# A change to a kernel

A Trainium2 kernel in Tile for eight cores. Each change is traced through the code before it is run; then its result is given, and at the end why.

## The inputs

From the reference program:

~~~python
D_MODEL = 1024
BATCH = 1
SEQ = 256
DEPTH = 2
EPS = 1e-6
ROPE_THETA = 10000.0
BLOCK = 128
MLA_HEADS = 4
MLA_Q_RANK = 256
MLA_KV_RANK = 128
MLA_NOPE = 128
MLA_ROPE = 64
MLA_V = 128
MLA_QK = MLA_NOPE + MLA_ROPE
MLA_WIDTH = MLA_HEADS * MLA_V
SWA_HEADS = 8
SWA_KV_HEADS = 2
SWA_HEAD_DIM = 64
WINDOW = 128
SWA_WIDTH = SWA_HEADS * SWA_HEAD_DIM
MIX_WIDTH = MLA_WIDTH + SWA_WIDTH
IN_SPLITS = (MLA_Q_RANK, MLA_KV_RANK, MLA_ROPE,
             SWA_HEADS * SWA_HEAD_DIM, SWA_KV_HEADS * SWA_HEAD_DIM, SWA_KV_HEADS * SWA_HEAD_DIM)
IN_COLS = sum(IN_SPLITS)
D_FF = 2816
kernel_name = "hybrid_mla_swa_sink_macaron"
_drawn_inputs = setup_float32
def setup_float32(seed: int = 0) -> dict:
    key = jax.random.key(0)
    ks = iter(jax.random.split(key, 32))
    def w(shape, fan_in):
        return jax.random.normal(next(ks), shape, jnp.float32) * (fan_in ** -0.5)
    def gain(shape):
        return 1.0 + 0.02 * jax.random.normal(next(ks), shape, jnp.float32)
    L = DEPTH
    return {
        "x": jax.random.normal(next(ks), (BATCH, SEQ, D_MODEL), jnp.float32),
        "ffn1_norm": gain((L, D_MODEL)),
        "ffn1_w_gate": w((L, D_MODEL, D_FF), D_MODEL),
        "ffn1_w_up": w((L, D_MODEL, D_FF), D_MODEL),
        "ffn1_w_down": w((L, D_FF, D_MODEL), D_FF),
        "mix_norm": gain((L, D_MODEL)),
        "w_in": w((L, D_MODEL, IN_COLS), D_MODEL),
        "mla_q_a_norm": gain((L, MLA_Q_RANK)),
        "mla_w_q_b": w((L, MLA_Q_RANK, MLA_HEADS * MLA_QK), MLA_Q_RANK),
        "mla_kv_a_norm": gain((L, MLA_KV_RANK)),
        "mla_w_kv_b": w((L, MLA_KV_RANK, MLA_HEADS * (MLA_NOPE + MLA_V)), MLA_KV_RANK),
        "mla_q_norm": gain((L, MLA_QK)),
        "mla_k_norm": gain((L, MLA_QK)),
        "swa_q_norm": gain((L, SWA_HEAD_DIM)),
        "swa_k_norm": gain((L, SWA_HEAD_DIM)),
        "swa_sinks": 0.5 * jax.random.normal(next(ks), (L, SWA_HEADS), jnp.float32),
        "mla_out_norm": gain((L, MLA_WIDTH)),
        "swa_out_norm": gain((L, SWA_WIDTH)),
        "w_o": w((L, MIX_WIDTH, D_MODEL), MIX_WIDTH),
        "ffn2_norm": gain((L, D_MODEL)),
        "ffn2_w_gate": w((L, D_MODEL, D_FF), D_MODEL),
        "ffn2_w_up": w((L, D_MODEL, D_FF), D_MODEL),
        "ffn2_w_down": w((L, D_FF, D_MODEL), D_FF),
    }
def setup_float32(seed=0):
    import zlib
    import numpy as np
    out = dict(_drawn_inputs(seed))
    spreads = {}
    factors = {'ffn1_norm': 4.358,
     'mla_q_a_norm': 6.119,
     'mla_kv_a_norm': 3.104,
     'mla_q_norm': 6.181,
     'mla_k_norm': 6.209,
     'swa_q_norm': 6.41,
     'swa_k_norm': 6.016,
     'swa_sinks': 30.481,
     'mla_out_norm': 11.49,
     'swa_out_norm': 11.419,
     'ffn2_norm': 7.879}
    for name, (base, spread) in spreads.items():
        noise = np.random.default_rng([zlib.crc32(name.encode()), seed]).standard_normal(out[name].shape)
        drawn = base * np.exp(spread * noise) if base else spread * noise
        out[name] = __import__('jax').numpy.asarray(drawn.astype(out[name].dtype))
    for name, factor in factors.items():
        out[name] = (out[name] * factor).astype(out[name].dtype)
    return out
def setup_inputs():
    return {k: jnp.asarray(v).astype(jnp.bfloat16) for k, v in setup_float32(0).items()}
~~~

## The kernel

This version passes the check below.

~~~python
import numpy as np
import ml_dtypes
from concourse import mybir
import concourse.bass as bass
BF = mybir.dt.bfloat16
F16 = mybir.dt.float16
F32 = mybir.dt.float32
ALU = mybir.AluOpType
ACTF = mybir.ActivationFunctionType
AXX = mybir.AxisListType.X
CORES = ("core_a", "core_b", "hbm")
EPS = 1e-6
FT = (128, 128, 96)
WARM = 0.55
LAT = None
def input_shard_spec():
    return {
        "ffn1_w_gate": (None, None, CORES),
        "ffn1_w_up": (None, None, CORES),
        "ffn1_w_down": (None, CORES, None),
        "ffn2_w_gate": (None, None, CORES),
        "ffn2_w_up": (None, None, CORES),
        "ffn2_w_down": (None, CORES, None),
        "mla_w_q_b": (None, None, ("core_a", "core_b")),
        "mla_w_kv_b": (None, None, ("core_a", "core_b")),
        "swa_sinks": (None, CORES),
    }
def _consts():
    p = np.arange(128)
    ident = np.eye(128, dtype=np.float32)
    neg = np.float32(-1e30)
    prev = np.where(p[None, :] > p[:, None], 0.0, neg)
    diag = np.where(p[None, :] <= p[:, None], 0.0, neg)
    fold = np.zeros((128, 128), np.float32)
    for i in range(64):
        for a in (i, i + 64):
            for b in (i, i + 64):
                fold[a, b] = 1.0
    blk = np.zeros((128, 128), np.float32)
    blk[:64, :64] = 1.0
    blk[64:, 64:] = 1.0
    cb = np.concatenate([ident, prev, diag, fold, blk], 1).astype(ml_dtypes.bfloat16)
    pos = np.arange(256, dtype=np.float32)
    inv = (1.0 / (np.float32(10000.0) ** (np.arange(0, 64, 2, dtype=np.float32) / 64))).astype(np.float32)
    ang = (pos[:, None] * inv[None, :]).astype(np.float32)
    cos, sin = np.cos(ang).T, np.sin(ang).T
    trig = np.concatenate([cos, cos, -sin, sin], 0).astype(np.float32)
    return cb, np.ascontiguousarray(trig)
def kernel(tc, ins, outs):
    nc = tc.nc
    out = outs[0]
    V, S, T, G = nc.vector, nc.scalar, nc.tensor, nc.gpsimd
    cb_np, trig_np = _consts()
    cb_d = nc.inline_tensor(cb_np, name="cst_bf")
    trig_d = nc.inline_tensor(trig_np, name="cst_trig")
    pid = nc.sync.partition_id()
    S.preload_act_table_set("natural_log_exp_and_others")
    with (
        tc.sbuf_pool(name="w", bufs=1) as wp,
        tc.sbuf_pool(name="wk", bufs=2) as wk,
        tc.psum_pool(name="pa", bufs=4) as pa,
        tc.psum_pool(name="ps", bufs=3) as ps,
        tc.psum_pool(name="pw", bufs=1) as pw,
    ):
        NR = 72
        rows = wp.tile([NR, 128], BF, name="rows")
        V.memset(rows[:], 0.0)
        xt = [wp.tile([128, 1024], BF, name=f"xt{b}") for b in range(2)]
        cb = wp.tile([128, 640], BF, name="cb")
        rows0 = wp.tile([8, 128], BF, name="rows0")
        nc.scalar.dma_start(out=rows0[:], in_=ins["ffn1_norm"][0].rearrange("(a p) -> a p", p=128))
        nc.sync.dma_start(out=xt[0][:], in_=ins["x"][0, 0:128, :])
        nc.sync.dma_start(out=cb[:, 0:128], in_=cb_d[:, 0:128])
        ident, maskp, foldm, blkm = cb[:, 0:128], cb[:, 128:384], cb[:, 384:512], cb[:, 512:640]
        rows2 = wp.tile([16, 128], BF, name="rows2")
        sk = wp.tile([1, 2], BF, name="sk")
        trig = wp.tile([128, 256], F32, name="trig")
        def load_rows():
            def ld(r, n, ap, c0=0, c1=128):
                nc.sync.dma_start(out=rows[r:r + n, c0:c1], in_=ap)
            ld(0, 16, ins["ffn1_norm"][:, :].rearrange("l (a p) -> (l a) p", p=128))
            ld(16, 16, ins["mix_norm"][:, :].rearrange("l (a p) -> (l a) p", p=128))
            ld(32, 16, ins["ffn2_norm"][:, :].rearrange("l (a p) -> (l a) p", p=128))
            ld(48, 4, ins["mla_q_a_norm"][:, :].rearrange("l (a p) -> (l a) p", p=128))
            ld(52, 2, ins["mla_kv_a_norm"][:, :])
            ld(54, 2, ins["mla_q_norm"][:, 0:128])
            ld(56, 2, ins["mla_k_norm"][:, 0:128])
            for r0, nm, o in ((64, "mla_q_norm", 128), (66, "mla_k_norm", 128), (68, "swa_q_norm", 0), (70, "swa_k_norm", 0)):
                ld(r0, 2, ins[nm][:, o:o + 64], 0, 64)
            V.tensor_copy(rows[64:72, 64:96], rows[64:72, 32:64])
            V.tensor_copy(rows[64:72, 96:128], rows[64:72, 0:32])
            nc.sync.dma_start(out=trig[:], in_=trig_d[:, :])
            nc.sync.dma_start(out=rows2[:, 0:64], in_=ins["mla_out_norm"][:, :].rearrange("l (a p) -> (l a) p", p=64))
            nc.sync.dma_start(out=rows2[:, 64:128], in_=ins["swa_out_norm"][:, :].rearrange("l (a p) -> (l a) p", p=64))
            nc.sync.dma_start(out=sk[:], in_=ins["swa_sinks"][:, :].rearrange("l o -> o l"))
        xo = wp.tile([32, 1024], BF, name="xo")
        WG, WU, WD = {}, {}, {}
        pending, posts = [], []
        def soon(fn, now):
            if now:
                fn()
            else:
                posts.append(fn)
        def run_posts():
            while posts:
                posts.pop(0)()
        def fetch(behind=None, us=2.6):
            while pending and us >= pending[0][0]:
                t, fn, _ = pending.pop(0)
                us -= t
                d = fn()
                if behind is not None:
                    tc.add_manual_dep(
                        d.ins, behind.ins.name,
                        mybir.DependencyInfo(mybir.DependencyClass.Sync, mybir.DependencyReason.DATA),
                        reason="weights queue behind the exchange")
        def need(key):
            while any(p[2] == key for p in pending):
                fetch(None, pending[0][0])
        def piece(key, us, out_, in_, post=None):
            def go():
                d = nc.sync.dma_start(out=out_, in_=in_)
                if post is not None:
                    soon(post, key[0] == 0)
                return d
            pending.append((us, go, key))
        def load_ffn(l, w, first=False):
            nm = f"ffn{w}"
            for D, k in ((WG, "gate"), (WU, "up")):
                t = wp.tile([128, 8, 384], BF, name=f"W{k}{l}{w}", tag=f"W{k}", bufs=2)
                soon(lambda t=t: G.memset(t[:, :, 352:384], 0.0), l == 0)
                src = ins[f"{nm}_w_{k}"][l].rearrange("(a p) f -> p a f", p=128)
                D[l, w] = t
                if first:
                    nc.sync.dma_start(out=t[:, :, 0:352], in_=src)
                    if k == "gate":
                        nc.sync.dma_start(out=xt[1][:], in_=ins["x"][0, 128:256, :])
                        nc.sync.dma_start(out=cb[:, 128:640], in_=cb_d[:, 128:640])
                else:
                    for a in (0, 4):
                        piece((l, w), 1.1, t[:, a:a + 4, 0:352], src[:, a:a + 4])
            t = wp.tile([128, 3, 1024], BF, name=f"Wd{l}{w}", tag="Wd", bufs=2)
            src = ins[f"{nm}_w_down"][l]
            if first:
                nc.sync.dma_start(out=t[:, 0:2, :], in_=src[0:256, :].rearrange("(a p) d -> p a d", p=128))
                nc.sync.dma_start(out=t[0:96, 2, :], in_=src[256:352, :])
            else:
                for a in range(3):
                    P = FT[a]
                    piece((l, w), 0.8, t[0:P, a, :], src[128 * a:128 * a + P, :])
            WD[l, w] = t
        WIN, WQB, WKV, WO = {}, {}, {}, {}
        def load_mix(l):
            q = wp.tile([128, 2, 256], BF, name=f"WQB{l}")
            kv = wp.tile([128, 192], BF, name=f"WKV{l}")
            WQB[l], WKV[l] = q, kv
            if l == 0:
                WQB[l] = wp.tile([128, 2, 256], F32, name="WQB32")
                WKV[l] = wp.tile([128, 192], F32, name="WKV32")
            def qpost():
                G.tensor_copy(q[:, :, 192:224], q[:, :, 160:192])
                G.tensor_copy(q[:, :, 224:256], q[:, :, 128:160])
                if l == 0:
                    G.tensor_copy(WQB[l][:], q[:])
            def kvpost():
                if l == 0:
                    G.tensor_copy(WKV[l][:], kv[:])
            w = wp.tile([128, 8, 832], BF, name=f"WIN{l}", tag="WIN")
            src = ins["w_in"][l].rearrange("(a p) f -> p a f", p=128)
            def swap(o):
                def go():
                    G.tensor_copy(w[:, :, o + 64:o + 96], w[:, :, o + 32:o + 64])
                    G.tensor_copy(w[:, :, o + 96:o + 128], w[:, :, o:o + 32])
                return go
            piece((l, 'm'), 0.73, w[:, :, 448:512], src[:, :, bass.ds(pid * 64 + 448, 64)], swap(448))
            piece((l, 'm'), 0.73, w[:, :, 576:640], src[:, :, bass.ds((pid // 4) * 64 + 960, 64)], swap(576))
            piece((l, 'm'), 0.73, w[:, :, 704:768], src[:, :, 384:448], swap(704))
            for a in (0, 4):
                piece((l, 'm'), 1.2, w[:, a:a + 4, 0:384], src[:, a:a + 4, 0:384])
            piece((l, 'm'), 0.73, w[:, :, 384:448], src[:, :, bass.ds((pid // 4) * 64 + 1088, 64)])
            piece((l, 'm'), 0.55, q[:, :, 0:192], ins["mla_w_q_b"][l].rearrange("(a p) f -> p a f", p=128), qpost)
            piece((l, 'm'), 0.18, kv[:, 0:128], ins["mla_w_kv_b"][l][:, 0:128])
            piece((l, 'm'), 0.09, kv[:, 128:192], ins["mla_w_kv_b"][l][:, bass.ds((pid % 2) * 64 + 128, 64)], kvpost)
            WIN[l] = w
            o = wp.tile([128, 8, 1024], BF, name=f"WO{l}", tag="WO")
            for r in (0, 4):
                for b in (0, 1):
                    piece((l, 'o'), 1.57, o[64 * b:64 * b + 64, r:r + 4], ins["w_o"][l][512 * b:512 * b + 512, :].rearrange("(r p) d -> p r d", p=64)[:, r:r + 4])
            WO[l] = o
        load_ffn(0, 1, True)
        for h in range(2):
            nc.sync.dma_start(out=xo[16 * h:16 * h + 16, :], in_=ins["x"][0, bass.ds(pid * 16 + 128 * h, 16), :])
        load_rows()
        load_mix(0)
        load_ffn(0, 2)
        fetch(None, 10.0)
        def const(nm, dt, val=None, src=None):
            t = wp.tile([128, 128], dt, name=nm)
            if src is None:
                V.memset(t[:], val)
            else:
                V.tensor_copy(t[:], src)
            return t[:]
        ones = const("ones", BF, 1.0)
        ones16 = const("ones16", F16, 1.0)
        halves16 = const("halves16", F16, 0.5)
        epst = wp.tile([128, 1], F32, name="epst")
        V.memset(epst[:], EPS)
        def rsq(o, i, scale=1.0, bias=None):
            if bias is None:
                S.activation(o, i, ACTF.Ln, scale=scale)
            else:
                S.activation(o, i, ACTF.Ln, scale=scale, bias=bias)
            S.activation(o, o, ACTF.Exp, scale=-0.5)
        SQ = 1.0 / 16
        SS = 256.0
        warm = pw.tile([128, 256], F32, name="warm")
        wsrc = wp.tile([128, 256], BF, name="wsrc")
        V.memset(wsrc[:], 1.0)
        def keep_warm(n):
            for _ in range(n):
                T.matmul(warm[:], ones, wsrc[:], start=True, stop=True)
        keep_warm(17)
        g0ps = ps.tile([128, 8], BF, name="g0ps", tag="s")
        T.transpose(g0ps[:], rows0[:], ident[0:8, 0:8])
        gc0 = wp.tile([128, 8], F32, name="gc0")
        V.tensor_copy(gc0[:], g0ps[:])
        def bc(ap, n):
            return ap.unsqueeze(2).to_broadcast([128, ap.shape[1], n])
        XT, R0 = {}, {}
        def prelude(b):
            tp = pa.tile([128, 8, 128], BF, name="tp", tag="a")
            for dt in range(8):
                T.transpose(tp[:, dt, :], xt[b][:, 128 * dt:128 * dt + 128], ident)
            X0 = wp.tile([128, 2, 8, 128], BF, name=f"XT{b}")
            xg0 = wk.tile([128, 8, 128], F32, name="xg0", tag="big", bufs=1)
            for c in (slice(0, 4), slice(4, 8)):
                V.tensor_tensor(xg0[:, c], tp[:, c], bc(gc0[:, c], 128), ALU.mult)
                S.activation(X0[:, 0, c], xg0[:, c], ACTF.Copy)
                V.tensor_tensor(X0[:, 1, c], xg0[:, c], X0[:, 0, c], ALU.subtract)
            sq = wk.tile([128, 8, 128], BF, name="sq0", tag="Y")
            S.activation(sq[:], tp[:], ACTF.Square)
            XT[b] = X0
            return sq
        def prelude_r(b, sq):
            mp = ps.tile([128, 128], F32, name="mp0", tag="s")
            for dt in range(8):
                T.matmul(mp[:], ones, sq[:, dt, :], start=(dt == 0), stop=(dt == 7))
            r0 = wp.tile([128, 128], F32, name=f"r0_{b}")
            rsq(r0[:], mp[:], 1.0 / 1024, epst[:])
            R0[b] = r0
        X = {}
        gc = wp.tile([128, NR], F32, name="gc")
        gout = wp.tile([128, 16], F32, name="gout")
        sink = wp.tile([128, 2], F32, name="sink")
        nsink = wp.tile([128, 2], F32, name="nsink")
        gqk = wp.tile([128, 2], F32, name="gqk")
        ident16 = wp.tile([128, 128], F16, name="ident16")[:]
        blk16 = wp.tile([128, 128], F16, name="blk16")[:]
        fold = {0: wp.tile([128, 128], F32, name="fold32")[:], 1: wp.tile([128, 128], F16, name="fold16")[:]}
        def prelude2():
            for t, c in ((ident16, ident), (blk16, blkm), (fold[0], foldm), (fold[1], foldm)):
                V.tensor_copy(t, c)
            gps = ps.tile([128, NR], BF, name="gps", tag="s")
            T.transpose(gps[:], rows[:], ident[0:NR, 0:NR])
            V.tensor_copy(gc[:], gps[:])
            xop = ps.tile([128, 8, 32], BF, name="xop", tag="s")
            for dt in range(8):
                T.transpose(xop[:, dt, :], xo[:, 128 * dt:128 * dt + 128], ident[0:32, 0:32])
            for h in range(2):
                X[h] = wp.tile([128, 8, 16], F32, name=f"X0_{h}")
                V.tensor_copy(X[h][:], xop[:, :, 16 * h:16 * h + 16])
            g2ps = ps.tile([128, 16], BF, name="g2ps", tag="s")
            T.transpose(g2ps[:], rows2[:], ident[0:16, 0:16])
            V.tensor_copy(gout[:], g2ps[:])
            skp = ps.tile([128, 2], F32, name="skp", tag="s")
            T.matmul(skp[:], ones[0:1, :], sk[:], start=True, stop=True)
            V.tensor_copy(sink[:], skp[:])
            V.tensor_scalar(nsink[:], sink[:], -1.0, None, ALU.mult)
            V.scalar_tensor_tensor(gqk[:], gc[:, 54:56], 192.0 ** -0.5, gc[:, 56:58], ALU.mult, ALU.mult)
        TR, TQ = {}, {}
        def tables(l, V, hs=(0, 1)):
            if l not in TR:
                TR[l] = wp.tile([128, 2, 3, 128], F32, name=f"TR{l}", tag="TR")
                TQ[l] = wp.tile([128, 2, 2, 128], F32, name=f"TQ{l}", tag="TQ")
            tr, tq = TR[l], TQ[l]
            for h in hs:
                tg = trig[:, 128 * h:128 * h + 128]
                V.tensor_scalar(tr[:, h, 0, :], tg, gc[:, 68 + l:69 + l], 0.125, ALU.mult, ALU.mult)
                V.tensor_scalar(tr[:, h, 1, :], tg, gc[:, 70 + l:71 + l], None, ALU.mult)
                V.tensor_scalar(tr[:, h, 2, :], tg, gc[:, 66 + l:67 + l], None, ALU.mult)
                V.tensor_copy(tq[:, h, 0, :], gqk[:, l:l + 1].to_broadcast([128, 128]))
                V.tensor_scalar(tq[:, h, 1, :], tg, gc[:, 64 + l:65 + l], 192.0 ** -0.5, ALU.mult, ALU.mult)
        stages = [(l, s) for l in range(2) for s in ("f1", "mx", "f2")]
        RS, AGX = {}, {}
        for (l, s) in stages:
            for h in range(2):
                k = (l, s, h)
                RS[k] = wp.tile([128, 8, 16 if s == "mx" else 128], F32 if (l, s) == (0, "f1") else F16, name=f"RS{l}{s}{h}")
                if (l, s) == stages[-1]:
                    AGX[k] = wp.tile([128, 1024], BF, name=f"AGX{l}{s}{h}")
                else:
                    AGX[k] = wp.tile([128, 8, 1, 8, 16], F16, name=f"AGX{l}{s}{h}")
        shared = [t[:] for d in (RS, AGX) for t in d.values()]
        with tc.collective(replica_groups=[list(range(8))], shared_outs=shared, sems=24) as cc:
            sems = iter(cc.sems)
            def a2a(dst, src):
                sem = next(sems)
                cc.remote_dma_broadcast_einops(dst, src, remote_sem=sem, rearrange="R p S f -> S p R f")
                cc.wait_inc(sem, 16, acquire=[dst])
            def ag(dst, src, pat="R p f -> S p R f"):
                sem = next(sems)
                cc.remote_dma_broadcast_einops(dst, src, remote_sem=sem, repeat=pat)
                cc.wait_inc(sem, 16, acquire=[dst])
            def ffn_up(l, w, h, xins, rB):
                if (l, w) != (0, 1):
                    need((l, w))
                bulk[h] = True
                g = pa.tile([128, 384], F32, name="g", tag="a")
                u = pa.tile([128, 384], F32, name="u", tag="a")
                nq = len(xins(0))
                def up(dst, W):
                    for t in range(3):
                        for dt in range(8):
                            xs = xins(dt)
                            for j, xx in enumerate(xs):
                                T.matmul(dst[:, 128 * t:128 * t + 128], W[:, dt, 128 * t:128 * t + 128], xx,
                                         start=(dt == 0 and j == 0), stop=(dt == 7 and j == len(xs) - 1))
                        if t < 2:
                            yield (0.53 * nq, 0.0)
                yield from up(g, WG[l, w])
                yield (0.53 * nq, 0.0)
                if rB is None and (l, w) == (0, 1):
                    prelude_r(h, SQ0[h])
                    rB = R0[h][:]
                r3 = None if rB is None else rB.unsqueeze(1).to_broadcast([128, 3, 128])
                def v3(t):
                    return t[:].rearrange("p (t n) -> p t n", t=3)
                gs = wk.tile([128, 384], F32, name="gs")
                th = wk.tile([128, 384], F32, name="th")
                if rB is not None:
                    V.tensor_tensor(v3(gs), v3(g), r3, ALU.mult)
                    S.activation(th[:], gs[:], ACTF.Exp, scale=-1.0)
                else:
                    S.activation(th[:], g[:], ACTF.Exp, scale=-1.0)
                    V.tensor_scalar(gs[:], g[:], 1.0 / 16, None, ALU.mult)
                V.tensor_scalar(th[:], th[:], 1e18, None, ALU.min)
                yield from up(u, WU[l, w])
                S.activation(th[:], th[:], ACTF.Ln, bias=1.0)
                S.activation(th[:], th[:], ACTF.Exp, scale=-1.0)
                bulk[h] = False
                yield (0.53 * nq, 0.2)
                V.tensor_tensor(gs[:], gs[:], u[:], ALU.mult)
                if rB is not None:
                    V.tensor_tensor(v3(gs), v3(gs), r3, ALU.mult)
                    V.tensor_tensor(gs[:], gs[:], th[:], ALU.mult)
                    a = [wk.tile([128, 384], BF, name=f"ahl{j}") for j in range(2)]
                    S.activation(a[0][:], gs[:], ACTF.Copy)
                    V.tensor_tensor(a[1][:], gs[:], a[0][:], ALU.subtract)
                    yield (0.0, 2.8)
                    return a
                a = wk.tile([128, 384], F16, name="a")
                V.tensor_tensor(a[:], gs[:], th[:], ALU.mult)
                yield (0.0, 1.4)
                return [a]
            def ffn_down(l, w, h, aa):
                first = (l, w) == (0, 1)
                Y = wk.tile([128, 8, 8, 16], F32 if first else F16, name="Y1" if first else "Y", tag="big" if first else "Y", bufs=1 if first else 2)
                for half in range(2):
                    for j in range(4):
                        if j % 2 == 0:
                            d = ps.tile([128, 2, 128], F32, name="d", tag="s")
                        dt = 4 * half + j
                        for t in range(3):
                            P = FT[t]
                            for q, a in enumerate(aa):
                                T.matmul(d[:, j % 2, :], WD[l, w][0:P, t, 128 * dt:128 * dt + 128], a[0:P, 128 * t:128 * t + 128],
                                         start=(t == 0 and q == 0), stop=(t == 2 and q == len(aa) - 1))
                        if j % 2:
                            yield (0.4 * len(aa), 0.0)
                            ov = Y[:, :, 4 * half + j - 1:4 * half + j + 1, :].rearrange("p s d j -> p d s j")
                            iv = d[:].rearrange("p d (s j) -> p d s j", j=16)
                            if j == 1 or first:
                                last = S.activation(ov, iv, ACTF.Copy)
                            else:
                                last = V.tensor_copy(ov, iv)
                a2a(RS[l, f"f{w}", h][:], Y[:].rearrange("p s d j -> p s (d j)"))
                fetch(last)
            def ffn_sum(l, w, h):
                r = RS[l, f"f{w}", h]
                if (l, w) == (0, 1):
                    p = wk.tile([128, 128], F32, name="psum1", bufs=1)
                    V.tensor_reduce(p[:], r[:].rearrange("p r f -> p f r"), AXX, ALU.add)
                    yield (0.0, 1.2)
                    return p
                p = ps.tile([128, 128], F32, name="sum", tag="s")
                for R in range(8):
                    T.matmul(p[:], ident16, r[:, R, :], start=(R == 0), stop=(R == 7))
                yield (0.53, 0.1)
                return p
            def resid(k, p, c, gcol):
                l, s, h = k
                pv = p[:].rearrange("p (d j) -> p d j", j=16)
                if gcol is None:
                    xs = wk.tile([128, 8, 16], BF, name="xs")
                    V.scalar_tensor_tensor(xs[:], pv, c, X[h][:], ALU.mult, ALU.add)
                    tp = pa.tile([16, 8, 128], BF, name="tpo", tag="a")
                    for dt in range(8):
                        T.transpose(tp[:, dt, :], xs[:, dt, :], ident)
                    ob = wk.tile([16, 8, 128], BF, name="ob", tag="Y")
                    S.activation(ob[:, 0:4, :], tp[:, 0:4, :], ACTF.Copy)
                    V.tensor_copy(ob[:, 4:8, :], tp[:, 4:8, :])
                    ag(AGX[k][:], ob[:].rearrange("p a n -> p (a n)"), "R j f -> S (R j) f")
                    nc.sync.dma_start(out=out[0, 128 * h:128 * h + 128, :], in_=AGX[k][:])
                    return
                xn = wk.tile([128, 8, 16], F32, name=f"xn{h}")
                V.scalar_tensor_tensor(xn[:], pv, c, X[h][:], ALU.mult, ALU.add)
                X[h] = xn
                sq = wk.tile([128, 8, 16], BF, name="sq")
                S.activation(sq[:], xn[:], ACTF.Square)
                xg = wk.tile([128, 8, 16], F32, name="xg")
                V.tensor_tensor(xg[:], xn[:], bc(gc[:, gcol:gcol + 8], 16), ALU.mult)
                yield (0.0, 1.0 if s == "mx" else 1.5)
                mp = ps.tile([128, 16], F32, name="mp", tag="s")
                for dt in range(8):
                    T.matmul(mp[:], ones, sq[:, dt, :], start=(dt == 0), stop=(dt == 7))
                yield (0.2, 0.1)
                r = wk.tile([128, 16], F32, name="r")
                rsq(r[:], mp[:], 1.0 / 1024, epst[:])
                rb = r[:].unsqueeze(1).to_broadcast([128, 8, 16])
                hs = wk.tile([128, 8, 16], F16, name="hs")
                last = V.tensor_tensor(hs[:], xg[:], rb, ALU.mult)
                ag(AGX[k][:].rearrange("p r q d j -> p r (q d j)"), hs[:].rearrange("p d j -> p (d j)"))
                fetch(last, 1.2 if (l, s) == (0, "f1") else 2.6)
            KN, KR, KS, VM, VS = {}, {}, {}, {}, {}
            for l in range(2):
                D = F32 if l == 0 else F16
                KN[l] = wp.tile([128, 256], D, name=f"KN{l}")
                KR[l] = wp.tile([128, 256], D, name=f"KR{l}")
                KS[l] = wp.tile([128, 256], D, name=f"KS{l}")
                for h in range(2):
                    VM[l, h] = wp.tile([128, 64], F16, name=f"VM{l}{h}")
                    VS[l, h] = wp.tile([128, 64], F16, name=f"VS{l}{h}")
            def mix_attn(l, h):
                D = F32 if l == 0 else F16
                sx = str(l)
                xg = AGX[l, "f1", h]
                nx = 1
                W = WIN[l]
                hs = slice(128 * h, 128 * h + 128)
                def proj(dst, o):
                    for dt in range(8):
                        for q in range(nx):
                            T.matmul(dst, W[:, dt, o:o + 128], xg[:, :, q, dt, :], start=(dt == 0 and q == 0), stop=(dt == 7 and q == nx - 1))
                c1 = 0.53 * nx
                need((l, "m"))
                bulk[h] = True
                a0 = pa.tile([128, 384], F32, name="a0", tag="a")
                a1 = pa.tile([128, 512], F32, name="a1p", tag="a")
                for i, o in ((2, 256), (0, 0), (1, 128)):
                    proj(a0[:, 128 * i:128 * i + 128], o)
                    yield (c1, 0.0)
                sqc = wk.tile([128, 384], F16, name="sqc")
                S.activation(sqc[:], a0[:], ACTF.Square, scale=SQ)
                cq = wk.tile([128, 2, 128], D, name="cq" + sx, tag="cq")
                V.tensor_scalar(cq[:, 0, :], a0[:, 0:128], gc[:, 48 + 2 * l:49 + 2 * l], None, ALU.mult)
                V.tensor_scalar(cq[:, 1, :], a0[:, 128:256], gc[:, 49 + 2 * l:50 + 2 * l], None, ALU.mult)
                proj(a1[:, 0:128], 448)
                yield (c1, 0.0)
                s2 = ps.tile([128, 256], F32, name="s2", tag="s")
                T.matmul(s2[:, 128:256], ones16, sqc[:, 256:384], start=True, stop=True)
                for i in range(2):
                    T.matmul(s2[:, 0:128], ones16, sqc[:, 128 * i:128 * i + 128], start=(i == 0), stop=(i == 1))
                ru = wk.tile([128, 128], F32, name="ru")
                rsq(ru[:], s2[:, 128:256], SS / 128, epst[:])
                tq = wk.tile([128, 128], F32, name="tq")
                V.tensor_scalar(tq[:], s2[:, 0:128], EPS / 256, EPS * EPS / SS, ALU.mult, ALU.add)
                proj(a1[:, 128:256], 576)
                yield (c1 + 0.2, 0.0)
                ckv = wk.tile([128, 128], D, name="ckv" + sx, tag="ckv")
                V.scalar_tensor_tensor(ckv[:], a0[:, 256:384], gc[:, 52 + l:53 + l], ru[:], ALU.mult, ALU.mult)
                b0 = pa.tile([128, 448], F32, name="b0", tag="a")
                for i in range(2):
                    for k in range(2):
                        T.matmul(b0[:, 128 * i:128 * i + 128], WQB[l][:, k, 128 * i:128 * i + 128], cq[:, k, :], start=(k == 0), stop=(k == 1))
                yield (0.3 if l else 1.05, 0.5)
                sq2 = wk.tile([128, 384], F16, name="sq2")
                S.activation(sq2[:, 0:256], b0[:, 0:256], ACTF.Square, scale=SQ)
                qt = wk.tile([128, 2, 128], F32, name="qt")
                V.tensor_tensor(qt[:].rearrange("p a n -> p (a n)"), b0[:, 0:256], TQ[l][:, h].rearrange("p a n -> p (a n)"), ALU.mult)
                proj(a1[:, 256:384], 704)
                T.matmul(b0[:, 256:384], WKV[l][:, 0:128], ckv[:], start=True, stop=True)
                T.matmul(b0[:, 384:448], ckv[:], WKV[l][:, 128:192], start=True, stop=True)
                yield (c1 + (0.15 if l else 0.5), 0.4)
                sqs = wk.tile([128, 384], F16, name="sqs")
                S.activation(sqs[:], a1[:, 0:384], ACTF.Square, scale=SQ)
                S.activation(sq2[:, 256:384], b0[:, 256:384], ACTF.Square, scale=SQ)
                rp = wk.tile([128, 384], D, name="rp" + sx, tag="rp")
                V.tensor_tensor(rp[:], a1[:, 0:384], TR[l][:, h].rearrange("p a n -> p (a n)"), ALU.mult)
                s3 = ps.tile([128, 512], F32, name="s3", tag="s")
                T.matmul(s3[:, 0:128], ones16, sq2[:, 0:128], start=True, stop=False)
                T.matmul(s3[:, 0:128], halves16, sq2[:, 128:256], start=False, stop=True)
                proj(a1[:, 384:512], 384)
                bulk[h] = False
                yield (c1 + 0.13, 0.2)
                rq_ = wk.tile([128, 128], F32, name="rq_")
                V.scalar_tensor_tensor(rq_[:], s3[:, 0:128], 1.0 / 192, tq[:], ALU.mult, ALU.add)
                T.matmul(s3[:, 256:512], halves16, sqs[:, 0:256], start=True, stop=True)
                T.matmul(s3[:, 128:256], ones16, sq2[:, 256:384], start=True, stop=False)
                T.matmul(s3[:, 128:256], halves16, sqs[:, 256:384], start=False, stop=True)
                fo = ps.tile([128, 256], F32, name="fo", tag="s")
                T.matmul(fo[:], fold[l], rp[:, 128:384], start=True, stop=True)
                rqk = wk.tile([128, 384], F32, name="rqk")
                rsq(rq_[:], rq_[:], SS)
                S.activation(rqk[:, 0:128], s3[:, 128:256], ACTF.Ln, scale=SS / 192, bias=epst[:])
                S.activation(rqk[:, 128:384], s3[:, 256:512], ACTF.Ln, scale=SS / 64, bias=epst[:])
                S.activation(rqk[:], rqk[:], ACTF.Exp, scale=-0.5)
                S.activation(VM[l, h][:], b0[:, 384:448], ACTF.Copy)
                vt = wk.tile([64, 128], F16, name="vt")
                V.tensor_copy(vt[:], a1[0:64, 384:512])
                qf = wk.tile([128, 2, 128], D, name="qf" + sx, tag="qf")
                V.tensor_tensor(qf[:], qt[:], rq_[:].unsqueeze(1).to_broadcast([128, 2, 128]), ALU.mult)
                V.tensor_tensor(KN[l][:, hs], b0[:, 256:384], rqk[:, 0:128], ALU.mult)
                V.tensor_tensor(KR[l][:, hs], fo[:, 128:256], rqk[:, 0:128], ALU.mult)
                qsw = wk.tile([128, 128], D, name="qsw" + sx, tag="qsw")
                G.tensor_tensor(qsw[:], rp[:, 0:128], rqk[:, 128:256], ALU.mult)
                V.tensor_tensor(KS[l][:, hs], fo[:, 0:128], rqk[:, 256:384], ALU.mult)
                yield (0.4 if l else 0.8, 2.6)
                nk = 128 * (h + 1)
                sc = pa.tile([128, 2, 256], F32, name="sc", tag="a")
                T.matmul(sc[:, 0, 0:nk], qf[:, 0, :], KN[l][:, 0:nk], start=True, stop=False)
                T.matmul(sc[:, 0, 0:nk], qf[:, 1, :], KR[l][:, 0:nk], start=False, stop=False)
                T.matmul(sc[:, 0, nk - 128:nk], ident, maskp[:, 128:256], start=False, stop=True)
                T.matmul(sc[:, 1, 0:nk], qsw[:], KS[l][:, 0:nk], start=True, stop=False)
                T.matmul(sc[:, 1, 0:nk], ident, maskp[:, 256 - nk:256], start=False, stop=True)
                vtp = ps.tile([128, 64], F16, name="vtp", tag="s")
                T.transpose(vtp[:], vt[:], ident16[0:64, 0:64])
                yield (0.35 * (h + 1) if l else 0.9 * (h + 1), 0.2)
                nm = wk.tile([128, 2], F32, name="nm")
                V.tensor_reduce(nm[:], sc[:, :, 0:nk], AXX, ALU.max, negate=True)
                V.tensor_tensor(nm[:, 1:2], nm[:, 1:2], nsink[:, l:l + 1], ALU.min)
                V.tensor_copy(VS[l, h][:], vtp[:])
                p = wk.tile([128, 2, 256], F16, name="p")
                sm = wk.tile([128, 3], F32, name="sm")
                S.activation(p[:, 0, 0:nk], sc[:, 0, 0:nk], ACTF.Exp, bias=nm[:, 0:1], accum_out=sm[:, 0:1])
                S.activation(p[:, 1, 0:nk], sc[:, 1, 0:nk], ACTF.Exp, bias=nm[:, 1:2], accum_out=sm[:, 1:2])
                S.activation(sm[:, 2:3], sink[:, l:l + 1], ACTF.Exp, bias=nm[:, 1:2])
                V.tensor_tensor(sm[:, 1:2], sm[:, 1:2], sm[:, 2:3], ALU.add)
                rs = wk.tile([128, 2], F32, name="rs")
                V.reciprocal(rs[:], sm[:, 0:2])
                for i in range(2):
                    V.tensor_scalar(p[:, i, 0:nk], p[:, i, 0:nk], rs[:, i:i + 1], None, ALU.mult)
                yield (0.0, 2.8)
                pt = ps.tile([128, 2, 2, 128], F16, name="pt", tag="s")
                for i in range(2):
                    for kb in range(h + 1):
                        T.transpose(pt[:, i, kb, :], p[:, i, 128 * kb:128 * kb + 128], ident16)
                pT = wk.tile([128, 2, 2, 128], F16, name="pT")
                S.activation(pT[:, 0, 0:h + 1], pt[:, 0, 0:h + 1], ACTF.Copy)
                V.tensor_copy(pT[:, 1, 0:h + 1], pt[:, 1, 0:h + 1])
                yield (0.27 * (h + 1), 0.85)
                av = ps.tile([128, 128], F32, name="av", tag="s")
                for i, VV in ((0, VM), (1, VS)):
                    for kb in range(h + 1):
                        T.matmul(av[64 * i:64 * i + 64, :], VV[l, kb][:], pT[:, i, kb, :], start=(kb == 0), stop=(kb == h))
                o = wk.tile([128, 8, 16], F16, name="o")
                last = S.activation(o[:].rearrange("p r j -> p (r j)"), av[:], ACTF.Copy)
                a2a(RS[l, "mx", h][:], o[:])
                fetch(last, 3.2)
                if l == 0:
                    run_posts()
                yield (0.27 * (h + 1), 3.0)
            def mix_out(l, h):
                need((l, "o"))
                r = RS[l, "mx", h]
                sq = wk.tile([128, 8, 16], F16, name="sqo")
                S.activation(sq[:], r[:], ACTF.Square, scale=SQ)
                og = wk.tile([128, 8, 16], F32, name="og", tag="xg")
                V.tensor_tensor(og[:], r[:], bc(gout[:, 8 * l:8 * l + 8], 16), ALU.mult)
                so = ps.tile([128, 16], F32, name="so", tag="s")
                for R in range(8):
                    T.matmul(so[:], blk16, sq[:, R, :], start=(R == 0), stop=(R == 7))
                ro = wk.tile([128, 16], F32, name="ro")
                rsq(ro[:], so[:], SS / 512, epst[:])
                yield (0.3, 0.87)
                mixed = wk.tile([128, 8, 16], F16, name="mixed")
                V.tensor_tensor(mixed[:], og[:], ro[:].unsqueeze(1).to_broadcast([128, 8, 16]), ALU.mult)
                po = ps.tile([128, 128], F32, name="po", tag="s")
                for dt in range(8):
                    for R in range(8):
                        T.matmul(po[:, 16 * dt:16 * dt + 16], WO[l][:, R, 128 * dt:128 * dt + 128], mixed[:, R, :], start=(R == 0), stop=(R == 7))
                    if dt == 3:
                        yield (1.0, 0.3)
                yield (1.0, 0.2)
                return po
            def ffn_in(l, w, h):
                if (l, w) == (0, 1):
                    return (lambda dt: [XT[h][:, 0, dt, :], XT[h][:, 1, dt, :]]), None
                t = AGX[(l, "mx", h) if w == 2 else (l - 1, "f2", h)]
                return (lambda dt: [t[:, :, 0, dt, :]]), None
            SQ0 = {}
            bulk = [False, False]
            downs = [0]
            def chain(h):
                SQ0[h] = prelude(h)
                yield (0.9, 2.0)
                for l in range(2):
                    xin, rB = ffn_in(l, 1, h)
                    a = yield from ffn_up(l, 1, h, xin, rB)
                    yield from ffn_down(l, 1, h, a)
                    downs[0] += 1
                    if downs[0] == 1:
                        prelude2()
                        tables(0, G)
                    elif downs[0] == 3:
                        run_posts()
                    if (l, h) == (0, 1):
                        load_ffn(1, 1)
                    yield (0.0, 4.6) if l == 0 else (0.0, 3.1)
                    p = yield from ffn_sum(l, 1, h)
                    yield from resid((l, "f1", h), p, 0.5 if l == 0 else 8.0, 16 + 8 * l)
                    yield (0.0, 4.0 if l == 0 else 3.2)
                    yield from mix_attn(l, h)
                    p = yield from mix_out(l, h)
                    yield from resid((l, "mx", h), p, 1.0, 32 + 8 * l)
                    if (l, h) == (0, 1):
                        load_mix(1)
                    yield (0.0, 3.3)
                    xin, rB = ffn_in(l, 2, h)
                    a = yield from ffn_up(l, 2, h, xin, rB)
                    if l == 0 and h == 1:
                        tables(1, V, (0,))
                    yield from ffn_down(l, 2, h, a)
                    if l == 0 and h == 1:
                        load_ffn(1, 2)
                        tables(1, V, (1,))
                    yield (0.0, 3.3)
                    p = yield from ffn_sum(l, 2, h)
                    yield from resid((l, "f2", h), p, 8.0, 8 if l == 0 else None)
                    yield (0.0, 3.3)
            gens, ready, pe = [chain(0), chain(1)], [0.0, 3.0], 0.0
            live, step = [True, True], [0, 0]
            E = mybir.EngineType
            with tc.manual_schedule(engines={E.PE, E.Pool}):
                while any(live):
                    h = min((i for i in range(2) if live[i]), key=lambda i: (max(ready[i], pe), bulk[i], i))
                    gap = ready[h] - pe
                    if gap > 0.4:
                        keep_warm(int(gap * WARM / 0.133))
                    try:
                        c = next(gens[h])
                    except StopIteration:
                        live[h] = False
                        continue
                    lat = LAT[h][step[h]] if LAT else c[1]
                    step[h] += 1
                    if c[0]:
                        pe = max(pe, ready[h]) + c[0]
                        ready[h] = pe + lat
                    else:
                        ready[h] += lat
~~~

## The check

Each version is built for the chip and then run in the instruction-level simulator with its race detector on. The run must end, and the outputs must be finite and agree with the reference within bounds. A version can fail by a data race, a semaphore race, a deadlock, NaN or inf, wrong values, a read of memory that it has not written, or a refusal by the build. The simulator fills memory that was never written with NaN and refuses most reads of bytes that still belong to an earlier tile. Tile gives a tile its slot at its first write; tiles of one tag take their slots in the order in which the code first writes them, while other ready work may be reordered; a deadlock over slots is found when the kernel is built.

## Change 1, to the kernel above

~~~diff
--- before.py
+++ after.py
@@ -315,6 +315,7 @@
             def ffn_up(l, w, h, xins, rB):
                 if (l, w) != (0, 1):
                     need((l, w))
+                    run_posts()
                 bulk[h] = True
                 g = pa.tile([128, 384], F32, name="g", tag="a")
                 u = pa.tile([128, 384], F32, name="u", tag="a")
@@ -380,8 +381,8 @@
                             yield (0.4 * len(aa), 0.0)
                             ov = Y[:, :, 4 * half + j - 1:4 * half + j + 1, :].rearrange("p s d j -> p d s j")
                             iv = d[:].rearrange("p d (s j) -> p d s j", j=16)
-                            if j == 1 or first:
-                                last = S.activation(ov, iv, ACTF.Copy)
+                            if j == 1:
+                                S.activation(ov, iv, ACTF.Copy)
                             else:
                                 last = V.tensor_copy(ov, iv)
                 a2a(RS[l, f"f{w}", h][:], Y[:].rearrange("p s d j -> p s (d j)"))
@@ -431,7 +432,7 @@
                 hs = wk.tile([128, 8, 16], F16, name="hs")
                 last = V.tensor_tensor(hs[:], xg[:], rb, ALU.mult)
                 ag(AGX[k][:].rearrange("p r q d j -> p r (q d j)"), hs[:].rearrange("p d j -> p (d j)"))
-                fetch(last, 1.2 if (l, s) == (0, "f1") else 2.6)
+                fetch(last, 2.6 if s == "mx" else 1.2)
             KN, KR, KS, VM, VS = {}, {}, {}, {}, {}
             for l in range(2):
                 D = F32 if l == 0 else F16
@@ -454,6 +455,7 @@
                             T.matmul(dst, W[:, dt, o:o + 128], xg[:, :, q, dt, :], start=(dt == 0 and q == 0), stop=(dt == 7 and q == nx - 1))
                 c1 = 0.53 * nx
                 need((l, "m"))
+                run_posts()
                 bulk[h] = True
                 a0 = pa.tile([128, 384], F32, name="a0", tag="a")
                 a1 = pa.tile([128, 512], F32, name="a1p", tag="a")
~~~

### Trace

1. The hunks, in order.
- `ffn_up`: adds `run_posts()` after `need((l, w))` for every call except (0,1). This moves Pool memsets and copies on WG/WU (tags Wgate, Wup, `bufs=2`), WIN (one slot), WQB and WKV.
- `ffn_down`: for `first`, j=3 evacuates `d` with `V.tensor_copy` where ScalarE did it. `last` is now bound only on j=3. Touches `d` (pool `ps`, tag "s") and `Y1` (F32, tag "big").
- `resid`: the fetch budget falls from 2.6 to 1.2 for (1,f1) and (0,f2); (0,f1) and "mx" keep theirs.
- `mix_attn`: adds `run_posts()` after `need((l, "m"))`.

2. Is `last` always bound at `fetch(last)`? j runs 0..3 in each half, and `if j % 2:` selects j=1 and j=3. j=1 takes ScalarE without binding; j=3 binds VectorE. The final value is the half 1, j=3 copy. For non-first calls that was already the final value. For the first call it moves from a ScalarE to a VectorE instruction. Bound on every path.

3. Is the new VectorE copy legal? `iv` is one F32 PSUM input, [128,2,8,16]; `ov` is F32 SBUF of the same shape. The Trainium skill's PSUM page lets VectorE read PSUM and gives collisions by bank and quadrant. The j=1 and j=3 copies use different `d` tiles, because a new one is made at j=0 and j=2. Each is a tile written by PE and read by one engine, so Tile orders the copy after the t=2 matmul. `Y1` gets dt pairs (0,1), (2,3), (4,5), (6,7): all 8 written, by two engines to disjoint bytes, before the a2a reads `Y[:]`. The values are plain F32 copies either way.

4. Could `Y1` in the one-slot tag "big" deadlock? Its order is xg0 and Y1 per chain, and Y1's first write is still the half 0, j=1 ScalarE copy. The VectorE copies come later into the same tile, and the release of the preceding holder rests on earlier code. No cycle appears.

5. Can an early post run before its data? `piece` issues `d = nc.sync.dma_start(...)` and only then calls `soon(post, key[0] == 0)`. For l=0 the post runs at once. For l=1 it enters `posts` after its DMA is in the program, so `swap(448)` reads w[:, :, 480:512] with a tracked write behind it. The memset posts read nothing. Source before copy is kept.

6. Does the smaller budget leave something unfetched? The m1 pieces are 0.73 ×3, 1.2 ×2, 0.73, 0.55, 0.18, 0.09, queued behind the (1,1) pieces (4×1.1 + 3×0.8 = 6.8). With 1.2, each f2 `resid` of l=0 issues at most one 1.1 or 1.2 piece, or smaller ones up to the total. Some m1 pieces may still be pending at `downs[0] == 3`, whose `run_posts()` would miss their swaps. `need((1, "m"))` drains them in `mix_attn(1,0)`: each `fetch(None, pending[0][0])` meets `us >= pending[0][0]` with equality, so it always pops one. The added `run_posts()` follows before any `proj`. Columns 512:576, 640:704, 768:832 and WQB 192:256 are therefore written ahead of their readers. The hunk supplies what the budget cut would otherwise miss.

7. The same for FFN weights: the pad memset of 352:384 is posted at `load_ffn(1,1)` and `load_ffn(1,2)`. It is run at the latest by `run_posts()` in `ffn_up(1,1,·)` or `ffn_up(1,2,·)`, before the t=2 matmuls that read columns 256:384. Closed.

8. Can a post now claim a slot whose old readers come later in Pool or PE order? This is the deadlock question, since PE and Pool keep written order.
- W(1,1) takes W(0,1)'s slot; `load_ffn(1,1)` runs after `ffn_down(0,1,1)`, and chain 0 leads (`ready` 0.0 against 3.0).
- WIN1 takes WIN0's slot; `load_mix(1)` follows chain 1's layer 0 `mix_out` and `resid`, so chain 1's `proj` calls are written, and the leading chain 0's earlier still.
- W(1,2) takes W(0,2)'s slot; `load_ffn(1,2)` follows `ffn_down(0,2,1)`.

Each release comes from code already written, unless chain 0 falls a whole phase behind, which the picker `max(ready[i], pe)` makes unlikely.

9. Does Pool waiting on a weight DMA cycle with `qsw` or an exchange? A post waits for its DMA, the DMA waits for `behind`, an earlier V or S instruction, and for an old slot from step 8. All edges point backwards, on every core alike. This can cost time; no cycle is visible.

10. Semaphores: the a2a and ag calls are unchanged in number and order, so `sems=24` holds.

11. The riskiest new access is the late Pool swap into WIN1 with the smaller budget; `run_posts()` after `need((l, "m"))` closes it. The VectorE copy into `Y1` is ordered by tile tracking. No fault was found, and the forecast is a pass, with a slot stall under an unusual chain order as the remaining risk.

Verdict before the run: it passes the check (chance of passing: 90 in 100).

### Result

The version passed the check.

## Why change 1 passed

A near version read memory that it had not written, or went out of bounds:

~~~text
concourse.bass_interp.WorkerFailure: Worker process crashed during simulation: 1 (exit code 1), 2 (exit code 1), 3 (exit code 1), 4 (exit code 1), 5 (exit code 1), 7 (exit code 1), 8 (exit code 1)
Worker 1 raised RuntimeError: Attempt to read data for sbuf tensor WQB1_1465 (id: 179) accessed memory that's partially uninitialized
(The other workers' errors are in this exception's `raised`, and on stderr.)
~~~

From that version to this one:

~~~diff
--- before.py
+++ after.py
@@ -316,4 +316,5 @@
                 if (l, w) != (0, 1):
                     need((l, w))
+                    run_posts()
                 bulk[h] = True
                 g = pa.tile([128, 384], F32, name="g", tag="a")
@@ -381,6 +382,6 @@
                             ov = Y[:, :, 4 * half + j - 1:4 * half + j + 1, :].rearrange("p s d j -> p d s j")
                             iv = d[:].rearrange("p d (s j) -> p d s j", j=16)
-                            if j == 1 or first:
-                                last = S.activation(ov, iv, ACTF.Copy)
+                            if j == 1:
+                                S.activation(ov, iv, ACTF.Copy)
                             else:
                                 last = V.tensor_copy(ov, iv)
@@ -432,5 +433,5 @@
                 last = V.tensor_tensor(hs[:], xg[:], rb, ALU.mult)
                 ag(AGX[k][:].rearrange("p r q d j -> p r (q d j)"), hs[:].rearrange("p d j -> p (d j)"))
-                fetch(last, 1.2 if (l, s) == (0, "f1") else 2.6)
+                fetch(last, 2.6 if s == "mx" else 1.2)
             KN, KR, KS, VM, VS = {}, {}, {}, {}, {}
             for l in range(2):
@@ -455,4 +456,5 @@
                 c1 = 0.53 * nx
                 need((l, "m"))
+                run_posts()
                 bulk[h] = True
                 a0 = pa.tile([128, 384], F32, name="a0", tag="a")
@@ -620,5 +622,5 @@
                     p = yield from ffn_sum(l, 1, h)
                     yield from resid((l, "f1", h), p, 0.5 if l == 0 else 8.0, 16 + 8 * l)
-                    yield (0.0, 3.3)
+                    yield (0.0, 4.0 if l == 0 else 3.2)
                     yield from mix_attn(l, h)
                     p = yield from mix_out(l, h)
~~~

The riskiest place is layer 1's Pool posts. `piece` issues the DMA, then `soon(post, key[0] == 0)` only queues the post for layer 1. `need((l, "m"))` drains pending DMAs and does not run layer 1's queued posts. The added `run_posts()` after it runs `qpost`, which writes WQB1 columns 192:256, before `mix_attn` reads them.

The near version lacks that line. Its remaining calls are at the end of `mix_attn` for `l == 0` and at `downs[0] == 3`. Any piece fetched after the latter call leaves its post unrun when layer 1's projections are written. The message fits: WQB1 is "partially uninitialized". The DMA fills `q[:, :, 0:192]`, while the `b0` matmul with i=1 reads columns 128:256, so, with the DMA forced by `need`, the unwritten part is 192:256, which only `qpost` writes.

The kernel before change 1 had neither added call. Its yield `4.0 if l==0 else 3.2`, against the near version's 3.3, feeds the `ready` picker and is the only line in which the two differ; since that kernel passed, its written order must have fetched the piece before `downs[0] == 3`. This protection was by schedule only. Against this fault the new version no longer depends on that order, even with the 1.2 budget.

The rule comes from the code (a queued post must run before its columns are read) and the message (here the read of the partially uninitialized WQB1 was refused).

On a chip. No chip run of this version is shown, and a pass in the simulator leaves that open.

The trace in hindsight. The forecast was right. Step 6 decided it: it saw that pieces "may still be pending at `downs[0] == 3`" and that `run_posts()` after `need` writes WQB 192:256 before the readers. One detail of step 1 is false: no Pool copy on WKV moves, because `kvpost` does nothing for l=1 and at l=0 a post runs at once; nothing in the forecast rests on it. Recounted: 4×1.1 + 3×0.8 = 6.8; six exchanges per layer and chain make 24, matching step 10. Step 8 rests on a guess, since the picker order was called "unlikely" to invert rather than computed; it missed that change 1 alters no yield and no `bulk` line, so the chain order is that of the kernel that passed. The pass settles step 8's doubt, and step 9's about a cycle, for this built order only.

To carry over. When a change moves the prefetch budget or timing of a kernel that queues derived copies as separate posts, check that the posts are run after the forced drain of their DMAs and before the first reader, not merely at some earlier point of the schedule.
